# A change to a kernel

A Trainium2 kernel in raw Bass. Each change is traced through the code before it is run; then its result is given, and at the end why.

## The inputs

From the reference program:

~~~python
D_MODEL = 2048
BATCH = 1
SEQ = 256
DEPTH = 1
ATTN_WIDTH = D_MODEL // 2
ATTN_HEAD_DIM = 128
ATTN_HEADS = ATTN_WIDTH // ATTN_HEAD_DIM
DILATED_BRANCHES = ((128, 1), (512, 4), (2048, 16))
ROPE_THETA = 500000.0
ROPE_DIM = ATTN_HEAD_DIM // 4
HG_WIDTH = D_MODEL - ATTN_WIDTH
HG_EXPAND = 128
HG_HEADS = HG_WIDTH // HG_EXPAND
HG_CHUNK = 64
MIX_WIDTH = ATTN_WIDTH + HG_WIDTH
IN_COLS = 3 * ATTN_WIDTH + 4 * HG_WIDTH
D_FF = 4 * D_MODEL
N_MOD = 6
EPS = 1e-6
N_MIXERS = 3
SB_HEADS = 16
SB_HEAD_DIM = D_MODEL // SB_HEADS
SB_WIDTH = SB_HEADS * SB_HEAD_DIM
Q_BLOCK = 128
GM_CHUNK = 128
GM_GROUPS = 16
GM_WIDTH = D_MODEL
GM_GROUP_DIM = GM_WIDTH // GM_GROUPS
SSD_INNER = 2 * D_MODEL
SSD_HEAD_DIM = 64
SSD_HEADS = SSD_INNER // SSD_HEAD_DIM
SSD_GROUPS = 8
SSD_HPG = SSD_HEADS // SSD_GROUPS
SSD_STATE = 128
SSD_CONV = 4
SSD_CHUNK = 128
SSD_CONV_DIM = SSD_INNER + 2 * SSD_GROUPS * SSD_STATE
SSD_PROJ = SSD_INNER + SSD_CONV_DIM + SSD_HEADS
def setup_inputs(seed=0):
    out = dict(first_inputs(seed))
    for name, value in second_inputs(seed + 1).items():
        if name != "x":
            out[name + "_2"] = value
    return out
def setup_inputs(seed=0):
    import zlib
    import numpy as np
    out = dict(_drawn_inputs(seed))
    spreads = {}
    factors = {'norm1_w': 4.108,
     'q_norm_w': 8.0,
     'k_norm_w': 8.0,
     'attn_out_norm_w': 4.353,
     'hg_lb_logits': 6.899,
     'hg_norm_w': 6.569,
     'norm_mix_g_2': 4.396,
     'norm_mlp_g_2': 3.654,
     'sb_q_norm_g_2': 8.0,
     'sb_k_norm_g_2': 8.0}
    for name, (base, spread) in spreads.items():
        noise = np.random.default_rng([zlib.crc32(name.encode()), seed]).standard_normal(out[name].shape)
        drawn = base * np.exp(spread * noise) if base else spread * noise
        out[name] = __import__('jax').numpy.asarray(drawn.astype(out[name].dtype))
    for name, factor in factors.items():
        out[name] = (out[name] * factor).astype(out[name].dtype)
    return out
~~~

## The kernel

This version passes the check below. Parts that the changes do not touch are left out, as marked.

~~~python
from contextlib import ExitStack
import concourse.bass as bass
import numpy as np
from concourse import mybir
F32 = mybir.dt.float32
F32R = mybir.dt.float32r
I32 = mybir.dt.int32
U8 = mybir.dt.uint8
ALU = mybir.AluOpType
ACT = mybir.ActivationFunctionType
AX_X = mybir.AxisListType.X
P = 128
S, D = 256, 2048
T = S // P
KT = D // P
NC_ = 512
CH = 4
HD = 128
# ... lines 19 to 27 left out
HG_GROUPS, AT_GROUPS, SB_GROUPS = HW // NC_, AW // NC_, D // NC_
# ... lines 29 to 42 left out
ADA_EARLY = ADA_BLOCKS - D // NC_
ADA_SLOTS = 4 * ADA_EARLY
OUT_ORDER = WO_ORDER = [(b, k) for b in range(3) for k in (0, 1, 2)] + [(b, 3) for b in range(3)] + [(3, k) for k in range(4)]
QUARTERS = D // NC_
# ... lines 47 to 63 stand in the diff
    first, last = sum(per(x) for x in range(slot)), 2 * ADA_SLOTS
    return range(min(first, last), min(first + per(slot), last))
def ada_collected(slot):
    return [n for q in ada_pieces(slot) if q % KT == KT - 1 for n in (2 * (q // KT), 2 * (q // KT) + 1)]
WIDE, NARROW, TAIL, NEXT = (6, 7, 4, 5, 2, 3), (6, 7), (2, 3, 7, 4, 5), (6, 7, 2, 3, 0, 1)
# ... lines 69 to 72 left out
QUARTER_BANKS = 6, 7
MIX_JOBS = 2 + HG_GROUPS + 2 * AT_GROUPS
POWER_OF = {0: 1, 1: 2 + 2 * AT_GROUPS, 3: MIX_JOBS + 3, 5: MIX_JOBS + 4 + 2 * SB_GROUPS}
LEVELS = (1, 2, 4, 8, 16)
WIDTHS = (0, 1, 2, 4, 8, 16, 32, 64, 128)
NFINE = 1 + len(LEVELS)
NLV = len(WIDTHS)
MLP_LOOPS = ((0, 5), (5, 6), (6, NU // 2 - 1)), ((0, NU // 2 - 1),)
def build(nc, a, out):
    ctx = ExitStack()
    with ctx:
        def sb(name, shape, dt=F32, c=ctx):
            return c.enter_context(nc.sbuf_tensor(name, shape, dt))
        def sem(name):
            return ctx.enter_context(nc.semaphore(name))
        X = sb("X", [P, T, D])
        to_line_a = sb("to_line_a", [P, 96])
        A_hi, A_lo = sb("A_hi", [P, KT, S], F32R), sb("A_lo", [P, KT, S], F32R)
        raw = sb("raw", [P, CH, CH, NC_])
        w_hi, w_lo = sb("w_hi", [P, CH, CH, NC_], F32R), sb("w_lo", [P, CH, CH, NC_], F32R)
        ident, ones = sb("ident", [P, P]), sb("ones", [P, P])
        neg_s = sb("neg_s", [P, P])
        below, above = sb("below", [P, P]), sb("above", [P, P])
        count, maskadd = sb("count", [P, 3 * P]), sb("maskadd", [P, 3 * P])
        lv_mask = sb("lv_mask", [P, len(LEVELS), P], U8)
# ... lines 98 to 105 left out
        ssq, rstd, mhalf = sb("ssq", [P, 8]), sb("rstd", [P, 8]), sb("mhalf", [P, 8])
# ... lines 107 to 118 left out
        AM = sb("AM", [P, 3, GH, P], c=over)
# ... lines 120 to 122 left out
        MS = sb("MS", [P, 2, D], c=start)
# ... lines 124 to 127 left out
        ACC = sb("ACC", [P, T, D])
# ... lines 129 to 132 left out
        Y0 = raw[:, 2:4, :, :].rearrange("p j k n -> p j (k n)")
        VN = V1[:, :, 0:NC_]
        V1_heads = V1[:, :, :].rearrange("p t (h e) -> p t h e", e=HD + 1)
        setup = MS[:, :, :].rearrange("p a n -> p (a n)")
        small = turned[:, :, :].rearrange("p a n -> p (a n)")
        ada_slots = ada_raw[:, :, :].rearrange("p j (h n) -> p (j h) n", n=2 * NC_)
        ada_sum_of = [setup[:, D + 2 * NC_ * i:D + 2 * NC_ * (i + 1)] for i in range(2)]
        PS = ctx.enter_context(nc.psum_tensor("PS", [P, 8, NC_], F32))
        params_in, pos_in, bcast_in, x_in = sem("params_in"), sem("pos_in"), sem("bcast_in"), sem("x_in")
        sbw_in, w_rdy = sem("sbw_in"), sem("w_rdy")
        raw_in = [sem(f"raw_in{j}") for j in range(CH)]
        hi_rdy, lo_rdy, chunk_done = sem("hi_rdy"), sem("lo_rdy"), sem("chunk_done")
        pool_const, dve_const, act_const, pe_const = (sem(n) for n in ("pool_const", "dve_const", "act_const", "pe_const"))
        ada_in = [sem(f"ada_in{j}") for j in range(RING)]
        ada_used, ada_pe, ada_sum, arg_rdy = sem("ada_used"), sem("ada_pe"), sem("ada_sum"), sem("arg_rdy")
        ring_in = [sem(f"ring_in{j}") for j in range(CH)]
        parts_rdy = sem("parts_rdy")
# ... lines 150 to 155 stand in the diff
        gate_diag, gate_mm, gate_rdy = sem("gate_diag"), sem("gate_mm"), sem("gate_rdy")
        relu_rdy, sq_rdy, h_tr, h_hi, h_lo, acc_read = (sem(n) for n in ("relu_rdy", "sq_rdy", "h_tr", "h_hi", "h_lo", "acc_read"))
        q_sig, f_rdy, g_sig, lv_wide = (sem(n) for n in ("q_sig", "f_rdy", "g_sig", "lv_wide"))
        hg_tr, lv_rdy, lv_mm, lv_cp = (sem(n) for n in ("hg_tr", "lv_rdy", "lv_mm", "lv_cp"))
        o_mm, o_sq, o_out = sem("o_mm"), sem("o_sq"), sem("o_out")
        sq_act, n_mul, n_rdy, n_tr, v_ones, rl_rdy = (sem(n) for n in ("sq_act", "n_mul", "n_rdy", "n_tr", "v_ones", "rl_rdy"))
        s_mm, s_max, p_exp, p_rdy, pT_mm, pT_rdy, pv_mm, pv_out = (
            sem(n) for n in ("s_mm", "s_max", "p_exp", "p_rdy", "pT_mm", "pT_rdy", "pv_mm", "pv_out"))
        stored, out_half = sem("stored"), sem("out_half")
        pairs = (0, 2, 4)
        def hg_cols(g):
            return MIX[:, :, AW + NC_ * g:AW + NC_ * (g + 1)]
        def mix_part(j):
            return {"steps": (2 * j, 2 * j + 1), "first": 2 * j, "banks": MIX_BANKS[j]}
        def bank(i, lo=0, hi=NC_):
            return PS[:, i, lo:hi]
        def heads_t(tile, i):
            return tile[:, 2 * i:2 * i + 2, :].rearrange("p h s -> p (h s)")
        def split_hi(act, B, j):
            act.wait_ge(raw_in[j], 16 * (B + 1))
            if not isinstance(B, int) or B >= 1:
                act.wait_ge(chunk_done, 4 * (B - 1) + j + 1)
            act.activation(w_hi[:, j, :, :], raw[:, j, :, :], ACT.Copy).then_inc(hi_rdy, 1)
        def split_lo(dve, B, j):
            dve.wait_ge(hi_rdy, 4 * B + j + 1)
            dve.tensor_tensor(w_lo[:, j, :, :], raw[:, j, :, :], w_hi[:, j, :, :].bitcast(F32),
                              ALU.subtract).then_inc(lo_rdy, 1)
        def chunk(pe, B, j, pair, hi, lo, start, stop, between=None, tokens=range(T)):
            pe.wait_ge(lo_rdy, 4 * B + j + 1)
            for t in tokens:
                for k in range(CH):
                    h, l = hi(k, t), lo(k, t)
                    first, last = start and k == 0, stop and k == CH - 1
                    pe.matmul(bank(pair + t), h, w_hi[:, j, k, :], start=first, stop=False)
                    pe.matmul(bank(pair + t), h, w_lo[:, j, k, :], start=False, stop=False)
                    mm = pe.matmul(bank(pair + t), l, w_hi[:, j, k, :], start=False, stop=last)
                if between is not None and t == 0:
                    between()
            if T - 1 in tokens:
                mm.then_inc(chunk_done, 1)
            return mm
        def square_chunk(pe, B0, order, pos, take, between=None, tokens=range(T)):
            b, k = order[pos]
            mine = [x for x, (b_, _) in enumerate(order) if b_ == b]
            if pos == mine[0] and 0 in tokens:
                take(b % 3)
            return chunk(pe, B0 + pos // CH, pos % CH, pairs[b % 3], lambda i, t: A_hi[:, CH * k + i, P * t:P * t + P],
                         lambda i, t: A_lo[:, CH * k + i, P * t:P * t + P], pos == mine[0], pos == mine[-1], between, tokens=tokens)
        def last_of(order, b):
# ... lines 205 to 214 stand in the diff
            chunk(pe, B, j, pair, lambda k, t: A_hi[:, CH * j + k, P * t:P * t + P],
                  lambda k, t: A_lo[:, CH * j + k, P * t:P * t + P], j == 0, j == CH - 1, tokens=tokens)
        def turn_pe(pe, n, src, steps=ALL, first=0, banks=WIDE):
            for pos, i in enumerate(steps):
                if n in PIECES_BEFORE and pos % 2 == 0 and n != 1:
                    pe.wait_ge(y_rdy, PIECES_BEFORE[n] + pos // 2 + 1)
                if pos >= len(banks):
                    pe.wait_ge(a_lo, KT // 2 * n + first + pos - len(banks) + 1)
                for q in range(4):
                    kt, t = 2 * i + q // 2, q % 2
                    mm = pe.transpose(bank(banks[pos % len(banks)], P * q, P * q + P), src[:, t, kt * P:kt * P + P], ident[:, :])
                mm.then_inc(a_tr, 1)
        def block_steps(b):
            return {"steps": (2 * b, 2 * b + 1), "first": 2 * b}
# ... lines 229 to 235 left out
        def turn_act(act, n, g, s=None, tmp=None, steps=ALL, first=0, banks=WIDE, norm=None, between=None):
# ... lines 237 to 240 left out
            for pos, i in enumerate(steps):
                if norm and pos in (2, 4) and 2 * len(steps) == KT:
                    normalise(act, *norm, pos // 2 + 1)
                act.wait_ge(a_tr, KT // 2 * n + first + pos + 1)
# ... lines 245 to 247 left out
                if s is not None and pos >= 2:
                    act.wait_ge(a_lo, KT // 2 * n + first + pos - 1)
# ... lines 250 to 261 left out
        def turn_dve(dve, n, g, s=None, tmp=None, steps=ALL, first=0, banks=WIDE, between=None, tmp_at=0):
            dve.drain()
            for pos, i in enumerate(steps):
                dve.wait_ge(a_hi, KT // 2 * n + first + pos + 1)
                src, hi, lo = (bank(banks[pos % len(banks)]), *(x[:, 2 * i:2 * i + 2, :].rearrange("p k s -> p (k s)")
                                                              for x in (A_hi, A_lo)))
                if s is None:
                    for k in range(2):
                        c, kt = columns(i, k)
                        ins = dve.scalar_tensor_tensor(out=lo[:, c], in0=src[:, c], scalar=g[:, kt], in1=hi[:, c].bitcast(F32),
                                                       op0=ALU.mult, op1=ALU.subtract)
                else:
                    ins = dve.tensor_tensor(lo, tmp[:, (tmp_at + pos) % 2, :], hi.bitcast(F32), ALU.subtract)
                ins.then_inc(a_lo, 1)
# ... lines 276 to 283 left out
        def half_pe(pe, steps):
            for step in steps:
                t, i = divmod(step, CH)
                pe.wait_ge(y_rdy, PIECES_BEFORE[2] + step + 1)
                if step >= len(NEXT):
                    pe.wait_ge(a_lo, KT + step - len(NEXT) + 1)
                for q in range(CH):
                    c = P * (CH * i + q)
                    mm = pe.transpose(bank(NEXT[step % len(NEXT)], P * q, P * q + P), ACC[:, t, c:c + P], ident[:, :])
                mm.then_inc(a_tr, 1)
        def half_act(act, step):
            act.wait_ge(a_tr, KT + step + 1)
            if step >= 2:
                act.wait_ge(a_lo, KT + step - 1)
# ... lines 298 to 302 left out
            act.activation(half_of(A_hi, step), SQ[:, step % 2, :].rearrange("p (k s) -> p k s", s=P), ACT.Copy).then_inc(a_hi, 1)
        def half_dve(dve, step):
            dve.wait_ge(a_hi, KT + step + 1)
            dve.tensor_tensor(half_of(A_lo, step), SQ[:, step % 2, :].rearrange("p (k s) -> p k s", s=P),
                              half_of(A_hi, step).bitcast(F32), ALU.subtract).then_inc(a_lo, 1)
# ... lines 308 to 311 left out
        def rsqrt(dve, w, mul, add, meanwhile=None):
            dve.drain()
            dve.tensor_scalar(ssq[:, 0:w], ssq[:, 0:w], mul, add, ALU.mult, ALU.add).then_inc(sum_rdy, 1)
# ... lines 315 to 325 left out
        def _(sp):
# ... lines 327 to 331 left out
            def load(B, j, src):
                if isinstance(B, int) and B == 0 and j == 2:
                    sp.wait_ge(sum_rdy, 1)
                if not isinstance(B, int) or B >= 1:
                    sp.wait_ge(lo_rdy, 4 * (B - 1) + j + 1)
# ... lines 337 to 343 left out
            for piece in range(QUARTERS * KT):
# ... lines 345 to 353 left out
                if (q, k) == (0, CH - 1):
                    sp.dma_start(X[:, :, :], a["x"].rearrange("a (t p) d -> p (a t) d", p=P)).then_inc(x_in, 16)
# ... lines 356 to 374 left out
            def square(B0, w, order, ada):
                v = w.rearrange("a (j k p) (b n) -> p (a j) k b n", j=CH, p=P, n=NC_)
                for pos, (b, k) in enumerate(order):
# ... lines 378 to 382 left out
                    if ada and pos == CH * 3:
                        sp.wait_ge(ring_used, 8 * ADA_EARLY)
                        sp.dma_start(X[:, :, :], a["x"].rearrange("a (t p) d -> p (a t) d", p=P)).then_inc(x_in, 16)
            def mlp(M, w1, w2, gates):
# ... lines 387 to 400 left out
                first = KT // 2 + 1 if gates else 0
# ... lines 402 to 431 left out
            for b in range(D // NC_):
                cols = slice(NC_ * b, NC_ * b + NC_)
                sp.wait_ge(acc_read, 4 * 2 * NU + 2 * 2 - 3 + b)
                sp.dma_start(out[:, :, cols].rearrange("a (t p) n -> p (a t) n", p=P), X[:, :, cols]).then_inc(stored, 16)
# ... lines 436 to 449 stand in the diff
            def const(ins):
                ins.then_inc(pool_const, 1)
            const(pool.memset(ident[:, :], 0.0))
            const(pool.memset(ones[:, :], 1.0))
            const(pool.memset(below[:, :], 1.0))
            const(pool.memset(above[:, :], 1.0))
            const(pool.memset(mhalf[:, :], -0.5))
            const(pool.memset(zero_c[:, :], 0.0))
            const(pool.memset(one_c[:, :], 1.0))
            for f in range(HALF):
                ins = pool.memset(invf[:, f:f + 1], float(np.float32(THETA ** (-2.0 * f / (2 * HALF)))))
            const(ins)
            pool.wait_ge(pool_const, 8)
            const(pool.affine_select(out=ident[:, :], in_=ident[:, :], compare_op=ALU.not_equal, fill=1.0,
                                     base=0, pattern=[[-1, P]], channel_multiplier=1))
            const(pool.affine_select(out=below[:, :], in_=below[:, :], compare_op=ALU.is_gt, fill=0.0,
                                     base=0, pattern=[[-1, P]], channel_multiplier=1))
            const(pool.affine_select(out=above[:, :], in_=above[:, :], compare_op=ALU.is_gt, fill=0.0,
# ... lines 468 to 479 stand in the diff
                pool.memset(ACC[:, t, :], 0.0).then_inc(acc_read, 1)
            with pool.Fori(MIX_JOBS + 2, JOBS) as i:
                power(i)
        @block.scalar
        def _(act):
# ... lines 485 to 488 left out
            for i, name in enumerate(("q_norm_w", "k_norm_w")):
# ... lines 490 to 497 left out
            def hg_own(g, B0, s):
                if s == 4:
                    act.wait_ge(chunk_done, 4 * (B0 + 1))
                    act.activation(KN[:, :, :], PS[:, 0:2, :], ACT.Sigmoid).then_inc(q_sig, 1)
                if s == 8:
                    act.wait_ge(chunk_done, 4 * (B0 + 2))
# ... lines 504 to 514 left out
                if s == 12:
                    act.wait_ge(chunk_done, 4 * (B0 + 3))
# ... lines 517 to 545 left out
            def hg_stage(g, B0, s):
                if s - 1 in range(NFINE, NLV):
                    wide_copy(g, s - 1)
                if s == 0:
                    act.wait_ge(chunk_done, 4 * (B0 + 4))
# ... lines 551 to 553 left out
                if s == 11:
                    act.wait_ge(o_mm, g + 1)
                    act.activation(hg_cols(g), PS[:, 6:8, :], ACT.Square).then_inc(o_sq, 1)
# ... lines 557 to 570 left out
            def at_own(n, B0, s, by_row=False):
# ... lines 572 to 575 left out
                if s == steps["square"][0]:
# ... lines 577 to 579 left out
                    act.wait_ge(chunk_done, 4 * B0 + steps["square"][0])
                    from_pair(QN, 0, ACT.Square, by_row).then_inc(sq_act, 1)
                if s == steps["square"][1]:
                    act.wait_ge(chunk_done, 4 * B0 + steps["square"][1])
                    from_pair(KN, 1, ACT.Square, by_row).then_inc(sq_act, 1)
# ... lines 585 to 600 left out
            def at_stage(n, B0, s, stick):
                if s == 0:
                    act.wait_ge(chunk_done, 4 * (B0 + 3))
# ... lines 604 to 633 left out
                if s >= 3 and s % 2 == 1 and s <= 2 * GH + 1:
                    h = (s - 3) // 2
                    if stick:
                        act.wait_ge(arg_rdy, 4 * (n - AT_GROUPS) + h + 1)
                        act.activation(AMf[:, 0:384], AMf[:, 0:384], ACT.Exp).then_inc(pT_rdy, 1)
# ... lines 639 to 644 stand in the diff
            split_hi(act, 0, 0)
            for q in range(QUARTERS):
                turn_act(act, 0, g1, mod[:, SHIFT1, :], turned, steps=(2 * q, 2 * q + 1), first=2 * q, banks=QUARTER_BANKS)
# ... lines 648 to 650 left out
            for i, (kind, idx, B0, nb) in enumerate(groups):
                for s in range(0 if i else HEAD, CH * nb):
# ... lines 653 to 688 left out
            def mlp(m, M):
                def relu(B, U, pair):
                    act.wait_ge(chunk_done, 4 * (B + 1))
# ... lines 692 to 765 left out
        def _(dve):
            d = dve.drain
            rtf = rt[:, :, :].rearrange("p i n -> p (i n)")
            def block_squares(b):
                for t in range(T):
                    xs = X[:, t, NC_ * b:NC_ * (b + 1)]
                    d()
                    dve.tensor_tensor_reduce(rtf, xs, xs, 1.0, 0.0, ALU.mult, ALU.add, ssq_blocks[:, b, t:t + 1])
            def root_of_blocks():
# ... lines 775 to 781 stand in the diff
            d()
            l0 = RB["lb"][0]
            dve.tensor_tensor(lbt[:, 16:24], colB[:, l0:l0 + 8], colB[:, l0 + 8:l0 + 16], ALU.max)
# ... lines 785 to 802 left out
                d()
            dve.tensor_scalar(ang, ang, 3.1415925, -3.1415925, ALU.min, ALU.max).then_inc(dve_const, 1)
            dve.wait_ge(act_const, 1)
# ... lines 806 to 811 stand in the diff
                    dve.tensor_scalar(dst, tmp_i, 0.0, None, ALU.is_equal)
                    d()
                dve.scalar_tensor_tensor(out=f_a, in0=dist, scalar=float(S + P), in1=f_a, op0=ALU.is_le, op1=ALU.add)
                d()
                dve.tensor_tensor(f_a, f_a, f_b, ALU.add)
                d()
                dve.scalar_tensor_tensor(out=count[:, :], in0=dist, scalar=float(S), in1=f_a, op0=ALU.is_ge, op1=ALU.mult)
                d()
            def masks():
                dve.tensor_scalar(maskadd[:, :], count[:, :], 0.5, None, ALU.is_gt)
                d()
                dve.tensor_scalar(maskadd[:, :], maskadd[:, :], -NEG, NEG, ALU.mult, ALU.add)
                for c in (2, 3):
                    dve.tensor_scalar(f_b, count[:, :], float(c), float(np.log(c)), ALU.is_equal, ALU.mult)
                    d()
# ... lines 827 to 850 stand in the diff
                dve.wait_ge(act_const, 4)
                dve.tensor_tensor(lbt[:, 16:24], lbt[:, 0:8], lbt[:, 8:16], ALU.add)
                dve.tensor_copy(gmix[:, 0:8], colB[:, 0:8])
# ... lines 854 to 864 left out
                for i, w in enumerate((wq_b, wk_b)):
# ... lines 866 to 884 left out
            def turn_first(step):
                turn_dve(dve, 0, g1, mod[:, SHIFT1, :], turned, steps=(step,), first=step,
                         banks=QUARTER_BANKS[step % 2:step % 2 + 1], tmp_at=step % 2)
            for q in range(QUARTERS):
                for k in range(KT):
                    if k in ADA_BY_PE[q]:
# ... lines 891 to 893 left out
                    dve.wait_ge(ada_in[piece % RING], 16 * (piece // RING + 1))
                    if k == 0:
                        ins = dve.tensor_scalar(acc, sl, sc[:, k:k + 1], None, ALU.mult)
# ... lines 897 to 914 stand in the diff
                    if (q, k) in LOW_AFTER:
                        n = LOW_AFTER[q, k]
                        split_lo(dve, n // CH, n % CH)
# ... lines 918 to 927 left out
            quarter_modulation(QUARTERS - 1)
# ... lines 929 to 936 left out
            def ada_sums(q):
# ... lines 938 to 941 left out
                else:
                    dve.wait_ge(ring_used, q)
                    ins = dve.scalar_tensor_tensor(out=acc, in0=ada_ring[:, q % CH, :], scalar=sc[:, k:k + 1],
                                                   in1=acc, op0=ALU.mult, op1=ALU.add)
                ins.then_inc(ring_used, 1)
            def selector(Z):
# ... lines 948 to 951 left out
                for c in (64, 96):
                    d()
                    ins = dve.tensor_tensor(Z[:, 96:128], Z[:, 96:128], ident[:, c:c + 32], ALU.add)
# ... lines 955 to 997 left out
            def level_copy(g, l):
# ... lines 999 to 1002 left out
                both = AM[:, 0:2, :, :].rearrange("p r h s -> p (r h) s")
                src = PS[:, b:b + 2, :].rearrange("p b (h s) -> p (b h) s", s=P)
                if l == 0:
                    dve.tensor_tensor(both, src, ident[:, :].unsqueeze(1).to_broadcast([P, 2 * GH, P]),
                                      ALU.mult).then_inc(lv_cp, 1)
                else:
                    m = lv_mask[:, LEVELS.index(w), :].unsqueeze(1).to_broadcast([P, 2 * GH, P])
                    dve.copy_predicated(both, m, src).then_inc(lv_cp, 1)
                d()
            def hg_stage(g, B0, s):
                if s == 1:
                    gate_mul(g)
# ... lines 1015 to 1019 left out
                if s == 11:
# ... lines 1021 to 1023 left out
                    dve.tensor_reduce(ssq[:, 0:8].rearrange("p (t h) -> p t h", t=T), heads, AX_X, ALU.add)
# ... lines 1025 to 1043 left out
            def head_norm(n, which, tile, b, scale2, rotate, by_row, meanwhile):
                dve.wait_ge(sq_act, 2 * n + which + 1)
                dve.tensor_reduce(ssq[:, 0:8], wide(tile[:, :, :]), AX_X, ALU.add)
                if rotate:
                    d()
                    dve.tensor_scalar(ssq[:, 0:8], ssq[:, 0:8], scale2 / HD, scale2 * EPS, ALU.mult, ALU.add).then_inc(sum_rdy, 1)
# ... lines 1050 to 1072 left out
            def at_stage(n, s, stick, col):
# ... lines 1074 to 1084 left out
                if s >= 2 and s % 2 == 0 and s <= 2 * GH:
                    h = s // 2 - 1
                    if stick:
# ... lines 1088 to 1093 left out
                        dve.tensor_tensor(diag(E0f[:, 384:768]), diag(E0f[:, 384:768]),
                                          above[:, :].unsqueeze(1).to_broadcast([P, 2, P]), ALU.mult).then_inc(p_rdy, 1)
# ... lines 1096 to 1112 left out
            for n in range(len(LOW_AFTER), CH * 3):
# ... lines 1114 to 1116 left out
            for i, (kind, idx, B0, nb) in enumerate(groups):
                for s in range(0 if i else HEAD, CH * nb):
                    if i:
                        pk, pi, pB, _ = groups[i - 1]
                        if pk == "hg":
# ... lines 1122 to 1127 stand in the diff
                    if kind == "hg" and idx == 1 and s > 12:
                        turn_dve(dve, 1, gmix, **mix_part(s - 13))
                    if kind == "hg" and idx == 1 and s == 15:
# ... lines 1131 to 1133 left out
                    if kind == "hg" and idx == 0:
                        if s == 10:
                            selector(SEL[:, :])
                        if s == 12:
                            dve.wait_ge(hg_tr, 1)
                            for t in range(T):
                                d()
                                dve.tensor_tensor_reduce(QN[:, :, :].rearrange("p t n -> p (t n)"), MIX[:, t, 0:AW],
                                                         MIX[:, t, 0:AW], 1.0, 0.0, ALU.mult, ALU.add, ssq[:, t:t + 1])
# ... lines 1143 to 1158 left out
            def out_block(b):
                dve.wait_ge(gate_rdy, b + 1)
                dve.wait_ge(x_in, 32)
                dve.wait_ge(chunk_done, CH * OUT0 + last_of(OUT_ORDER, b))
# ... lines 1163 to 1205 left out
            def last_half(t):
                if t == 0:
                    dve.wait_ge(out_half, 1)
                else:
                    dve.wait_ge(chunk_done, CH * (OUT0 + 4))
                ins = dve.tensor_tensor(VN[:, t, :], bank(t), gate_rows_of(3), ALU.mult)
# ... lines 1212 to 1221 left out
                dve.tensor_scalar(ssq[:, t:t + 1], ssq[:, t:t + 1], 1.0 / D, EPS, ALU.mult, ALU.add).then_inc(sum_rdy, 1)
                jobs.n += 1
            def rows_half(t):
                dve.wait_ge(rstd_rdy, jobs.n)
                for c in range(4):
                    cols = slice(NC_ * c, NC_ * c + NC_)
                    dve.tensor_scalar(ACC[:, t, cols], X[:, t, cols], rstd[:, t:t + 1], None, ALU.mult).then_inc(y_rdy, 1)
# ... lines 1229 to 1394 left out
        def _(pe):
# ... lines 1396 to 1405 left out
            def piece_sums(q, k):
                n, m = len(ADA_BY_PE[q]) + 1, ADA_BY_PE[q].index(k)
                piece = KT * q + k
                pe.wait_ge(ada_in[piece % RING], 16 * (piece // RING + 1))
                for c in range(8):
                    at = n * c + m
                    mm = pe.matmul(bank(QUARTER_BANKS[1], at, at + 1), ada_slots[:, piece % RING, P * c:P * c + P], sc[:, k:k + 1],
                                   start=True, stop=True)
                mm.then_inc(ada_pe, 1)
            def quarter_sums(q):
                n = len(ADA_BY_PE[q]) + 1
                pe.wait_ge(ada_used, ada_share(q, KT - 1, False))
                for c in range(8):
                    at = n * c + n - 1
                    mm = pe.matmul(bank(QUARTER_BANKS[1], at, at + 1), ada_sum_of[q % 2][:, P * c:P * c + P], ones[:, 0:1],
                                   start=True, stop=True)
                mm.then_inc(ada_sum, 1)
            def mod_columns(n0, n1, Z, b=6):
                pe.wait_ge(sel_rdy, 1)
                for r in range(4):
                    rhs = ada_part[:, n0:n1, :].rearrange("p n (c r) -> p (n c) r", r=4)[:, :, r]
                    mm = pe.matmul(bank(b, 0, 4 * (n1 - n0)), Z[:, 96 - 32 * r:224 - 32 * r], rhs,
                                   start=r == 0, stop=r == 3)
                mm.then_inc(mod_mm, 1)
            def turn_group(src, first_bank):
                for i in range(2):
                    for q in range(4):
                        h, t = 2 * i + q // 2, q % 2
                        mm = pe.transpose(bank(first_bank + i, P * q, P * q + P), src[:, t, HD * h:HD * (h + 1)], ident[:, :])
# ... lines 1435 to 1442 left out
            def hg_stage(g, s):
                if s < NLV:
                    l, b = s, level_bank(s, g)
                    if l == 0:
                        pe.wait_ge(pair_read[0], AT_GROUPS + 3 * g + 3)
                        pe.wait_ge(pair_read[1], AT_GROUPS + 3 * g + 2)
                        if g:
                            pe.wait_ge(a_lo, KT // 2 + 4)
# ... lines 1451 to 1464 left out
                    for h in range(GH):
                        if WIDTHS[l] == P:
                            mm = pe.matmul(bank(b, P * h, P * h + P), kT[:, h, 0:P], q_[:, h, P:S], start=True, stop=True)
                        else:
                            for t in range(T):
                                cols = slice(P * t, P * t + P)
                                mm = pe.matmul(bank(b + t, P * h, P * h + P), kT[:, h, cols], q_[:, h, cols], start=True, stop=True)
                    mm.then_inc(lv_mm, 1)
                if s == 10:
                    pe.wait_ge(lv_wide, (NLV - NFINE) * (g + 1))
                    pe.wait_ge(pair_read[0], AT_GROUPS + 3 * g + 2)
                    for h in range(GH):
# ... lines 1477 to 1479 left out
                        mm = pe.matmul(bank(7, P * h, P * h + P), AM[:, 1, h, :], VN[:, 1, cols], start=False, stop=True)
                    mm.then_inc(o_mm, 1)
# ... lines 1482 to 1493 left out
            def at_stage(n, s, stick):
                if s >= 1 and s % 2 == 1 and s <= 2 * GH - 1:
                    h = s // 2
                    if h == 0:
                        if stick:
                            pe.wait_ge(a_lo, 4 * KT // 2)
                    if not (isinstance(n, int) and n == 0 and h == 0):
                        pe.wait_ge(p_rdy, 4 * n + h)
                    if stick:
                        pe.matmul(bank(6, 0, S), kT[:, h, 0:P], qT[:, h, :], start=True, stop=True)
                        mm = pe.matmul(bank(6, S, S + P), kT[:, h, P:S], qT[:, h, P:S], start=True, stop=True)
                    else:
                        pe.matmul(bank(6, 0, P), qT[:, h, 0:P], kT[:, h, 0:P], start=True, stop=True)
                        mm = pe.matmul(bank(6, P, 3 * P), qT[:, h, P:S], kT[:, h, :], start=True, stop=True)
                    mm.then_inc(s_mm, 1)
                if s >= 2 and s % 2 == 0 and s <= 2 * GH:
# ... lines 1510 to 1513 left out
                    if stick:
                        L = E0f[:, 384:768]
# ... lines 1516 to 1518 left out
                        mm = pe.matmul(bank(7, S, S + P), below[:, :], L[:, S:S + P], start=True, stop=True)
                    else:
                        for i in range(3):
                            mm = pe.transpose(bank(7, P * i, P * i + P), E0f[:, 384 + P * i:512 + P * i], ident[:, :])
                    mm.then_inc(pT_mm, 1)
# ... lines 1524 to 1533 left out
                        pe.wait_ge(v_ones, 1)
                    pe.matmul(bank(7, 0, w), AMf[:, 0:P], v0, start=True, stop=True)
                    pe.matmul(bank(7, w, 2 * w), AMf[:, P:2 * P], v0, start=True, stop=False)
                    pe.matmul(bank(7, w, 2 * w), AMf[:, 2 * P:3 * P], v1, start=False, stop=True).then_inc(pv_mm, 1)
# ... lines 1538 to 1556 stand in the diff
                for s in range(0 if i else HEAD, CH * nb):
                    p = (s // CH) % 2 if kind == "hg" else s // CH
                    if i == 0:
                        if s == HEAD:
                            for b in range(3):
                                take(b)
                        at0_chunk(pe, s)
                    else:
# ... lines 1565 to 1569 left out
                        a_chunk(pe, B0 + s // CH, s % CH, pairs[p])
# ... lines 1571 to 1586 left out
                    if kind == "hg" and idx == 1:
# ... lines 1588 to 1591 left out
                        if s == 14:
                            pe.wait_ge(a_lo, KT // 2 + 2)
# ... lines 1594 to 1597 left out
            def tail(n, stick, turned, steps, B, order, early):
# ... lines 1599 to 1604 left out
                for s in range(2, 12):
                    if s - 2 < early:
                        pe.wait_ge(a_lo, KT // 2 * turned + min(len(steps), 2 * (s - 1)))
# ... lines 1608 to 1619 left out
            for pos in range(CH * 3):
                if pos < 3:
                    pe.wait_ge(a_lo, KT // 2 + 2 * (pos + 1))
                if pos == 6:
                    pe.wait_ge(gate_rdy, 4)
                if pos == OUT_EARLY:
                    pe.wait_ge(a_lo, 2 * KT // 2)
# ... lines 1627 to 1635 left out
            for pos in range(CH * 3, CH * 4):
                mm = square_chunk(pe, OUT0, OUT_ORDER, pos, take, tokens=(0,))
            mm.then_inc(out_half, 1)
# ... lines 1639 to 1644 left out
            for j in range(CH):
                pe.wait_ge(a_lo, KT + j + 1)
# ... lines 1647 to 1649 left out
            for j in range(CH):
                pe.wait_ge(a_lo, KT + CH + j + 1)
# ... lines 1652 to 1720 left out
            base = list(used)
# ... lines 1722 to 1770 left out
~~~

## The check

Each version is built for the chip and then run in the instruction-level simulator with its race detector on. The run must end, and the outputs must be finite and agree with the reference within bounds. A version can fail by a data race, a semaphore race, a deadlock, NaN or inf, wrong values, a read of memory that it has not written, or a refusal by the build. The simulator fills memory that was never written with NaN and refuses most reads of bytes that still belong to an earlier tile. The race detector takes semaphore waits and drains, with what follows from them, as order. Queue order serves between TensorE's matmuls and transposes, except in the row-tile case below; on another engine it does not order a compute instruction's write after an earlier compute instruction's read, whatever the distance. It also counts as data races, when nothing orders them, two engines on one PSUM bank and 32-partition quadrant, reads included; two matmuls from different row tiles of one tiling mode into one bank and quadrant; and two Pool instructions in which different Q7 cores both read or both write the same 16 partitions, the cores being counted from each operand's start partition. A wait on an engine's compute instruction covers its earlier compute instructions. Most reads of SBUF or PSUM bytes last written under another tensor's name are refused, padding included.

## Change 1, to the kernel above

~~~diff
--- before.py
+++ after.py
@@ -47,17 +47,16 @@
 RING = 2 * CH
 AT0_ORDER = [(b, k) for k in range(QUARTERS) for b in range(3)]
 HEAD = 3 * (QUARTERS - 1)
-ADA_BY_PE = (1, 3, 5, 7, 9, 11, 13), (3, 6, 9, 11), (3, 7, 11), (3, 7, 11)
-PIECES_AFTER = {0: (3,), 1: (6,), 2: (9, 11), 3: (3,), 4: (7,), 5: (11,), 6: (3,), 7: (7,), 8: (11,)}
+ADA_BY_PE = (3, 7, 11), (11, 13, 15), (11, 13, 15), (11, 13, 15)
 STAGE_LAG = 1
 def ada_share(q, k, mine):
     return sum((b in ADA_BY_PE[a]) == mine for a in range(QUARTERS) for b in range(KT) if (a, b) <= (q, k))
-LOADS_AFTER = {(0, 8): 0, (1, 0): 1, (1, 3): 2, (1, 8): 3, (2, 0): 4, (2, 4): 5, (2, 9): 6, (3, 0): 7, (3, 4): 8, (3, 9): 9}
-LOW_AFTER = {(0, 12): 0, (1, 5): 1, (1, 8): 2, (1, 13): 3, (2, 4): 4, (2, 8): 5, (2, 13): 6, (3, 4): 7, (3, 8): 8, (3, 13): 9}
+LOADS_AFTER = {(0, 9): 0, (1, 0): 1, (1, 6): 2, (1, 10): 3, (2, 0): 4, (2, 5): 5, (2, 10): 6, (3, 0): 7, (3, 5): 8, (3, 10): 9}
+LOW_AFTER = {(0, 12): 0, (1, 4): 1, (1, 9): 2, (1, 14): 3, (2, 4): 4, (2, 9): 5, (2, 14): 6, (3, 4): 7, (3, 9): 8, (3, 14): 9}
 ADA_FROM = HEAD + 1
 ADA_NONE = range(CH * OUT0 - 1, CH * OUT0 + 2)
 ADA_ONE = tuple(range(CH * (OUT0 - 4), CH * (OUT0 - 4) + 7)) + (CH * OUT0 + 3,)
-ADA_THREE = 17, 21, 36, 37, 49, 50
+ADA_THREE = 13, 21, 36, 37, 49, 50
 def ada_pieces(slot):
     def per(x):
         return 0 if x < ADA_FROM or x in ADA_NONE else 1 if x in ADA_ONE else 3 if x in ADA_THREE else 2
@@ -150,6 +149,7 @@
         gate_w_in, gate_w_used = [sem(f"gate_w_in{i}") for i in range(2)], sem("gate_w_used")
         ring_used, sel_rdy, mod_mm, mod_rdy = (sem(n) for n in ("ring_used", "sel_rdy", "mod_mm", "mod_rdy"))
         sum_rdy, rstd_rdy = sem("sum_rdy"), sem("rstd_rdy")
+        row_sq, ssq_set, level_drawn = sem("row_sq"), sem("ssq_set"), sem("level_drawn")
         y_rdy, x_done, row_rdy = sem("y_rdy"), sem("x_done"), sem("row_rdy")
         g_rdy, a_tr, a_hi, a_lo = sem("g_rdy"), sem("a_tr"), sem("a_hi"), sem("a_lo")
         pair_read = [sem(f"pair_read{i}") for i in range(3)]
@@ -205,10 +205,22 @@
             return max(x for x, (b_, _) in enumerate(order) if b_ == b) + 1
         def at0_chunk(pe, n):
             b, k = AT0_ORDER[n]
-            if b == 0:
-                pe.wait_ge(a_lo, 2 * (k + 1))
-            chunk(pe, n // CH, n % CH, pairs[b], lambda i, t: A_hi[:, CH * k + i, P * t:P * t + P],
-                  lambda i, t: A_lo[:, CH * k + i, P * t:P * t + P], k == 0, k == CH - 1)
+            if b:
+                chunk(pe, n // CH, n % CH, pairs[b], lambda i, t: A_hi[:, CH * k + i, P * t:P * t + P],
+                      lambda i, t: A_lo[:, CH * k + i, P * t:P * t + P], k == 0, k == CH - 1)
+                return
+            j = n % CH
+            pe.wait_ge(lo_rdy, n + 1)
+            for i in range(CH):
+                if i % 2 == 0:
+                    pe.wait_ge(a_lo, 2 * k + i // 2 + 1)
+                for t in range(T):
+                    h, l = (x[:, CH * k + i, P * t:P * t + P] for x in (A_hi, A_lo))
+                    first, last = k == 0 and i == 0, k == CH - 1 and i == CH - 1
+                    pe.matmul(bank(pairs[b] + t), h, w_hi[:, j, i, :], start=first, stop=False)
+                    pe.matmul(bank(pairs[b] + t), h, w_lo[:, j, i, :], start=False, stop=False)
+                    mm = pe.matmul(bank(pairs[b] + t), l, w_hi[:, j, i, :], start=False, stop=last)
+            mm.then_inc(chunk_done, 1)
         def a_chunk(pe, B, j, pair, turned=None, tokens=range(T)):
             if turned is not None:
                 pe.wait_ge(a_lo, KT // 2 * turned + 2 * (j + 1))
@@ -436,14 +448,13 @@
             sp.wait_ge(stored, 16 * D // NC_)
         ints = setup[:, 256:1024].bitcast(I32)
         dist, tmp_i = ints[:, 0:384], ints[:, 384:768]
-        rows_i, cols_i, xor_i = (setup[:, c:c + P].bitcast(I32) for c in (1024, 1152, 1280))
-        f_a, f_b = setup[:, 1408:1792], small[:, 512:896]
+        f_a, f_b = setup[:, 1408:1792], setup[:, 1024:1408]
         invf = small[:, 0:HALF]
         pos_i = rt[:, 0, 0:T].bitcast(I32)
         ang = small[:, 128:128 + T * HALF].rearrange("p (t f) -> p t f", t=T)
         kk = small[:, 256:256 + T * HALF].rearrange("p (t f) -> p t f", t=T)
         posf, lbt = small[:, 324:326], rt[:, 3, 0:24]
-        N_CONST = 15
+        N_CONST = 13
         JOBS = 1 + HG_GROUPS + 2 * AT_GROUPS + 1 + 2 + 1 + 2 * SB_GROUPS + 1
         @block.gpsimd
         def _(pool):
@@ -468,12 +479,28 @@
                                      base=0, pattern=[[1, P]], channel_multiplier=-1))
             const(pool.iota(dist[:, 0:P], pattern=[[-1, P]], base=S, channel_multiplier=1))
             const(pool.iota(dist[:, P:3 * P], pattern=[[-1, 2 * P]], base=S + P, channel_multiplier=1))
-            const(pool.iota(rows_i, pattern=[[0, P]], base=0, channel_multiplier=1))
-            const(pool.iota(cols_i, pattern=[[1, P]], base=0, channel_multiplier=0))
             def power(i):
                 pool.wait_ge(sum_rdy, i + 1)
                 pool.tensor_tensor(rstd[:, :], ssq[:, :], mhalf[:, :], ALU.pow).then_inc(rstd_rdy, 1)
-            for i in range(MIX_JOBS + 2):
+            power(0)
+            for i, w in enumerate(LEVELS):
+                drawn = setup[:, 1024 + P * (i % 2):1024 + P * (i % 2 + 1)]
+                upper = drawn.rearrange("p (b two w) -> p b two w", two=2, w=w)[:, :, 1, :]
+                nb = P // (2 * w)
+                if i >= 2:
+                    pool.wait_ge(level_drawn, 5 * (i - 2) + 5)
+                pool.memset(drawn, 0.0).then_inc(level_drawn, 1)
+                pool.wait_ge(level_drawn, 5 * i + 1)
+                pool.memset(upper, 1.0).then_inc(level_drawn, 1)
+                pool.wait_ge(level_drawn, 5 * i + 2)
+                pool.affine_select(out=upper, in_=upper, compare_op=ALU.is_gt, fill=0.0, base=1,
+                                   pattern=[[-2 * w, nb], [0, w]], channel_multiplier=1).then_inc(level_drawn, 1)
+                pool.wait_ge(level_drawn, 5 * i + 3)
+                pool.affine_select(out=upper, in_=upper, compare_op=ALU.is_gt, fill=0.0, base=w,
+                                   pattern=[[2 * w, nb], [0, w]], channel_multiplier=-1).then_inc(level_drawn, 1)
+                pool.wait_ge(level_drawn, 5 * i + 4)
+                pool.tensor_copy(lv_mask[:, i, :], drawn).then_inc(level_drawn, 1)
+            for i in range(1, MIX_JOBS + 2):
                 power(i)
             pool.wait_ge(a_tr, 3 * KT // 2)
             for t in range(T):
@@ -639,6 +666,10 @@
                     else:
                         act.wait_ge(pT_mm, 4 * n + h + 1)
                         act.activation(AMf[:, 0:384], bank(7, 0, 384), ACT.Copy).then_inc(pT_rdy, 1)
+            act.wait_ge(x_in, 16)
+            act.wait_ge(ssq_set, 1)
+            for t in range(T):
+                act.activation(Y0[:, t, :], X[:, t, :], ACT.Square, accum_out=ssq[:, t:t + 1]).then_inc(row_sq, 1)
             act.wait_ge(rstd_rdy, POWER_OF[0])
             for c in range(4):
                 normalise(act, X, X, c)
@@ -775,7 +806,7 @@
                 d()
                 dve.tensor_reduce(ssq[:, 0:T], ssq_blocks[:, :, :].rearrange("p b t -> p t b"), AX_X, ALU.add)
                 rsqrt(dve, T, 1.0 / D, EPS)
-            dve.memset(ssq[:, :], 1.0)
+            dve.memset(ssq[:, :], 1.0).then_inc(ssq_set, 1)
             dve.wait_ge(pe_const, 1)
             dve.tensor_copy(colA[:, :], bank(6, 0, P))
             dve.tensor_copy(colB[:, :], bank(6, P, P + NRB)).then_inc(dve_const, 1)
@@ -806,6 +837,7 @@
             dve.tensor_tensor(sc[:, :], sc[:, :], colB[:, RB["c"][0]:NRB], ALU.mult)
             d()
             def counts():
+                dve.wait_ge(level_drawn, 5 * len(LEVELS))
                 for mask, dst in ((3, f_a), (15, f_b)):
                     dve.tensor_scalar(tmp_i, dist, mask, None, ALU.bitwise_and)
                     d()
@@ -827,24 +859,8 @@
                     dve.tensor_tensor(maskadd[:, :], maskadd[:, :], f_b, ALU.add)
                     d()
                 dve.tensor_scalar(neg_s[:, :], above[:, :], -NEG, NEG, ALU.mult, ALU.add)
-            def level_masks():
-                low = setup[:, 0:P]
-                dve.tensor_tensor(xor_i, rows_i, cols_i, ALU.bitwise_xor)
-                d()
-                dve.scalar_tensor_tensor(out=f_a[:, 0:P], in0=xor_i, scalar=1.0, in1=above[:, :], op0=ALU.add, op1=ALU.mult)
-                d()
-                for i, w in enumerate(LEVELS):
-                    dve.tensor_scalar(low, f_a[:, 0:P], w + 1.0, None, ALU.is_ge)
-                    d()
-                    dve.scalar_tensor_tensor(out=lv_mask[:, i, :], in0=f_a[:, 0:P], scalar=2 * w + 1.0,
-                                             in1=low, op0=ALU.is_lt, op1=ALU.mult)
-                    d()
             def first_root():
-                dve.wait_ge(x_in, 16)
-                for t in range(T):
-                    dve.tensor_tensor_reduce(Y0[:, t, :], X[:, t, :], X[:, t, :], 1.0, 0.0, ALU.mult, ALU.add,
-                                             ssq[:, t:t + 1])
-                d()
+                dve.wait_ge(row_sq, T)
                 dve.tensor_scalar(ssq[:, 0:T], ssq[:, 0:T], 1.0 / D, EPS, ALU.mult, ALU.add).then_inc(sum_rdy, 1)
                 jobs.n += 1
             def bounds_and_angles():
@@ -897,18 +913,12 @@
                     else:
                         ins = dve.scalar_tensor_tensor(out=acc, in0=sl, scalar=sc[:, k:k + 1], in1=acc, op0=ALU.mult, op1=ALU.add)
                     ins.then_inc(ada_used, 1)
-                    if (q, k) == (0, 0):
-                        counts()
-                    if (q, k) == (0, 2):
-                        masks()
-                    if (q, k) == (0, 4):
+                    if (q, k) == (0, 8):
                         first_root()
                     if q and k == 0:
                         quarter_modulation(q - 1)
                     if q and k in (1, 2):
                         turn_first(2 * (q - 1) + k - 1)
-                    if (q, k) == (1, 7):
-                        level_masks()
                     if (q, k) == (2, 5):
                         dve.wait_ge(rstd_rdy, 1)
                         bounds_and_angles()
@@ -1122,6 +1132,10 @@
                             hg_stage(pi, pB, s)
                         else:
                             at_stage(pi, s - STAGE_LAG * (i == 1), False, None)
+                    if i == 0 and s == HEAD + 1:
+                        counts()
+                    if i == 0 and s == HEAD + 2:
+                        masks()
                     if i == 1:
                         at_own(0, PROJ0, CH * 3 + s, True)
                     hg_own(idx, B0, s) if kind == "hg" else at_own(idx, B0, s, True)
@@ -1538,19 +1552,18 @@
             def turn(n, src, **parts):
                 turn_pe(pe, n, src, **parts)
             pe.wait_ge(ada_used, 1)
-            for k in ADA_BY_PE[0]:
-                piece_sums(0, k)
             for q in range(QUARTERS):
+                for k in ADA_BY_PE[q]:
+                    piece_sums(q, k)
                 pe.wait_ge(y_rdy, q + 1)
                 turn(0, X, steps=(2 * q,), first=2 * q, banks=QUARTER_BANKS[:1])
                 quarter_sums(q)
+                if q in (1, 2):
+                    at0_chunk(pe, 3 * q - 1)
                 pe.wait_ge(mod_rdy, q + 1)
                 turn(0, X, steps=(2 * q + 1,), first=2 * q + 1, banks=QUARTER_BANKS[1:])
-                if q < QUARTERS - 1:
-                    for n in range(3 * q, 3 * q + 3):
-                        at0_chunk(pe, n)
-                        for k in PIECES_AFTER[n]:
-                            piece_sums(q + 1, k)
+                for n in ((0, 1), (3, 4), (6, 7, 8), ())[q]:
+                    at0_chunk(pe, n)
             groups = proj_groups()
             for i, (kind, idx, B0, nb) in enumerate(groups):
                 prev_used = list(used)
~~~

### Trace

1. Hunks in order.
 - Constants: `ADA_BY_PE`, `PIECES_AFTER` (dropped), `LOADS_AFTER`, `LOW_AFTER`, `ADA_THREE` (17 becomes 13).
 - Three semaphores: `row_sq`, `ssq_set`, `level_drawn`.
 - `at0_chunk`: b = 0 chunks wait on `a_lo` per half, banks 0 and 1.
 - Scratch views: `rows_i`, `cols_i`, `xor_i` gone, `f_b` moved to `setup[:, 1024:1408]`, `N_CONST` 13.
 - Pool: two iotas removed, `power(0)` split off, level masks drawn in `setup[:, 1024:1280]` and copied to `lv_mask`.
 - ACT: squares of X into `Y0` with sums into `ssq`.
 - DVE: `ssq_set` increment, `counts` waits, `level_masks` removed, `first_root` shortened and moved to (0, 8), `counts`/`masks` moved to HEAD+1 and HEAD+2.
 - PE: piece sums and at0 chunks reordered, banks 6, 7 and 0 to 5.

2. Constants. A DVE trigger would be lost if it sat on a piece given to PE. The triggers (0,8), (0,12), (1..3, 4/9/14), (2,5) and k = 0, 1, 2 avoid (3,7,11) for q = 0 and (11,13,15) for the others. `LOADS_AFTER` always precedes its `LOW_AFTER`: 0 at (0,9) before (0,12), 2 at (1,6) before (1,9), 9 at (3,10) before (3,14). Load waits: load 7 at (3,0) needs `lo_rdy` 4, given at (1,14); load 9 needs 6, given at (2,9).

3. `ADA_THREE`. Slots 10, 11, 12 take six pieces; slot 13 now takes 6, 7, 8; slot 17 takes 15, 16. Formerly slot 17 took 14, 15, 16. Piece 15 is still finished in slot 17, so `ada_collected` gives the same slot there, and the totals agree from slot 17 on.

4. PE order against the ring of 8. PE runs pieces 3, 7, 11, turns step 0, takes quarter sums, waits `mod_rdy` 1, turns step 1, then runs chunks 0, 1. Can chunk 1 block the loads it depends on? It needs `lo_rdy` 2 at (1,4) = piece 20, whose slot needs piece 12; pieces 3, 7, 11 are already consumed. Next pieces 27, 29, 31, step 2, sums, chunk 2 (`lo_rdy` 3 at (1,9)), step 3, chunks 3, 4. Chunk 4 needs `lo_rdy` 5 at (2,4) = piece 36, needing up to 28 freed; 27 went earlier. Then 43, 45, 47, chunk 5, chunks 6 to 8: chunk 8 needs (3,9) = piece 57, needing 49. No cycle. All of chunks 0 to 8 run once, in order.

5. `chunk_done` for splits: low index 6 at (2,14) needs `chunk_done` 3, from chunk 2 before q = 2. Index 9 at (3,14) needs 6, from chunk 5, issued after the q = 2 sums. Each is issued before any PE wait that depends on it. ACT's split order (lines 648-650) is left out; the number per quarter is unchanged at 1, 3, 3, 3.

6. Bank 7. Piece sums of q+1 write bank 7 after step 2q+1 was transposed there. Has ACT finished reading? Chunk 0, 3 or 6 (b = 0) lies in between and waits `a_lo` up to 2k+2 at i = 2, which follows `a_hi` and so ACT's read. The same wait frees bank 6 and both `turned` slots before step 2q+2. DVE's read of the sums ends before `mod_rdy`, which PE awaits before transposing into bank 7. Chunks 2 and 5 meanwhile use banks 4, 5.

7. `at0_chunk`, k = 1: i = 0, 1 read kt 4, 5, step 2, wait 3; i = 2, 3 read kt 6, 7, step 3, wait 4. `start` is true only at k = 0, i = 0, once per bank 0 and 1, and later matmuls accumulate. The Trainium skill's `first_mm` rule is kept, since t selects different banks. Chunk 2 reads steps 0 and 1, covered by chunk 0's waits in PE order.

8. ACT squares. `act.wait_ge(ssq_set, 1)` follows the DVE memset; `x_in` 16 covers X. `Y0` is `raw[:, 2:4]`; the load at j = 2 waits `sum_rdy` 1, which DVE gives only after `dve.wait_ge(row_sq, T)`. Pool reads all of `ssq` after `sum_rdy`. Normalising X in place follows `rstd_rdy` 1, which descends from both squares. DVE stops at (0,8) for them, while X was issued at (0,3), so no cycle.

9. Pool constants: seven memsets plus invf give 8, three selects 11, two iotas 13 = `N_CONST`.

10. Level masks. w = 1: `upper` is [P, 64, 1]; w = 16: [P, 4, 16]. First select keeps p + 1 - 2wb > 0, second keeps w + 2wb - p > 0, hence 2wb <= p < 2wb + w in upper-half columns. The old rule was xor in [w, 2w) with col > row: the same set. Values 0/1 go to U8 intact.

11. `level_drawn` counts. i = 0 gives 1 to 5; i = 2 waits 5 before reusing buffer 0; i = 4 waits 15. Can a wait be met by the wrong increment? The memset of i = 1 may overlap the copy of i = 0, but the wait for 6 needs both. Every operand starts at partition 0, so cores keep their own partitions. The operands are all SBUF. DVE's `wait_ge(level_drawn, 25)` precedes `f_b` writes and every later `lv_mask` read by DVE.

12. Moved `counts`/`masks`. Group 0 has 12 chunks, so s runs 9, 10, 11 and both calls happen. `f_b` left `small`, which is `turned` and by then overwritten by the turns; `setup[:, 1024:1408]` is written first by `is_equal`. `dist` at 256:640 must survive until s = 10. `ada_sum_of` begins at column 2048, so does not touch it. Pool's ACC memset comes after `a_tr` 24, far later. Masks end at s = 11, before softmax stages at i = 1. `d()` separates dependent steps in the printed lines. Allocation lines 107-132 and `bounds_and_angles`, which could reuse `setup`, are left out, so some risk stays.

13. No failing access is met. The riskiest new access is the late read of `dist` beside the reused columns 1024:1408; `dve.wait_ge(level_drawn, 5 * len(LEVELS))` closes the race, and liveness of MS rests on hidden lines. Forecast: the version should pass, with a stale `setup` read the chief alternative.

Verdict before the run: it passes the check (chance of passing: 75 in 100).

### Result

The version passed the check. It also gave the right result on a Trainium2 chip.

## Why change 1 passed

A near version failed with a data race:

~~~text
RaceCondition: Single-core race (core 0)
WRITE(MS) without proper synchronization with prior op READ(MS) which is Pool instruction #59, but this WRITE is only synchronized with Pool instructions through #34.
Prior Instruction I-1092 :  PL TensorCopy wait:S[level_drawn]>=24 out=[dt.uint8@lv_mask_set+512:[[640, 128], [1, 128]]] in=[dt.float32@MS_set+1024:[[4096, 128], [1, 128]]]  update:S[level_drawn]++1
[cut]
~~~

From that version to this one:

~~~diff
--- before.py
+++ after.py
@@ -838,4 +838,5 @@
             d()
             def counts():
+                dve.wait_ge(level_drawn, 5 * len(LEVELS))
                 for mask, dst in ((3, f_a), (15, f_b)):
                     dve.tensor_scalar(tmp_i, dist, mask, None, ALU.bitwise_and)
@@ -1016,6 +1017,4 @@
                                       ALU.mult).then_inc(lv_cp, 1)
                 else:
-                    if l == 1:
-                        dve.wait_ge(level_drawn, 5 * len(LEVELS))
                     m = lv_mask[:, LEVELS.index(w), :].unsqueeze(1).to_broadcast([P, 2 * GH, P])
                     dve.copy_predicated(both, m, src).then_inc(lv_cp, 1)
~~~

The new place most easily broken is columns 1024:1408 of `setup`, a view of `MS`. Pool draws the level masks there, alternating between columns 1024 and 1152, and DVE later writes `f_b = setup[:, 1024:1408]` in `counts()`. No shared instruction queue orders the two engines, so a semaphore must.

Each level increments `level_drawn` five times, so five levels give 25. The last increment belongs to the `tensor_copy` that reads `drawn` for i = 4. `dve.wait_ge(level_drawn, 5 * len(LEVELS))` at the head of `counts()` waits for that 25 before the first `f_b` write, and also covers the later reads of `lv_mask` on DVE.

The near version had the same wait only in `level_copy` at `l == 1`, after `counts()` had already run. Its message names the Pool copy with `level_drawn>=24`, reading MS at 1024 into `lv_mask` at 512, which is i = 4. It does not name the writer; that is likely the `is_equal` into `f_b`. The rule, that a write must be ordered after another engine's earlier read, comes from the message and the check's text.

The trace in hindsight. The forecast was right. Step 11 decided it: it counted five increments per level and put the wait for 25 before the `f_b` writes, the order whose absence the near run reports. Step 12 has one slip: "Allocation lines 107-132" are called left out, while the lines creating `AM`, `MS` and `ACC` among them are printed. The other counts hold on recounting.

Steps 5, 6 and 12 rested partly on left-out lines: the ACT split order, the reads in `quarter_modulation`, and `bounds_and_angles`. The pass settles in the simulator the doubt about late use of `setup`, and the chip gave the right result.

To carry over. When a change gives one engine's scratch columns to another engine, find the first write that reuses them and check that a wait on the last reader's completion stands before that write, and not merely before the use of the result.
